# A change to a kernel

A Trainium2 kernel in raw Bass. Each change is traced through the code before it is run; then its result is given, and at the end why.

## The inputs

From the reference program:

~~~python
D_MODEL = 1024
BATCH = 1
SEQ = 1024
DEPTH = 1
GRID_W = 64
EPS = 1e-6
D_MIX = D_MODEL
NA_HEAD_DIM = 64
NA_WIDTH = D_MIX // 2
NA_HEADS = NA_WIDTH // NA_HEAD_DIM
NA_KH = 8
NA_KW = 16
DN_HEAD_DIM = 128
DN_WIDTH = D_MIX - NA_WIDTH
DN_HEADS = DN_WIDTH // DN_HEAD_DIM
DN_CONV = 5
DN_CHUNK = 64
IN_SIZES = (NA_WIDTH,) * 4 + (DN_WIDTH,) * 4 + (DN_HEADS,) * 4
D_IN = sum(IN_SIZES)
MIX_WIDTH = D_MODEL
FNET_WIDTH = MIX_WIDTH // 2
FNET_GROUPS = 4
FNET_GROUP_DIM = FNET_WIDTH // FNET_GROUPS
HEAD_DIM = 64
N_Q_HEADS = (MIX_WIDTH - FNET_WIDTH) // HEAD_DIM
N_KV_HEADS = 2
GQA_GROUP = N_Q_HEADS // N_KV_HEADS
ATTN_WIDTH = N_Q_HEADS * HEAD_DIM
KV_WIDTH = N_KV_HEADS * HEAD_DIM
IN_WIDTH = FNET_WIDTH + ATTN_WIDTH + 2 * KV_WIDTH
D_FF = 2752
AXIS_DIM = HEAD_DIM // 2
ROPE_THETA = 10000.0
Q_BLOCK = 128
_drawn_inputs = setup_inputs
def setup_inputs(seed=0):
    out = dict(first_inputs(seed))
    for name, value in second_inputs(seed + 1).items():
        if name != "x":
            out[name + "_2"] = value
    return out
def setup_inputs(seed=0):
    import zlib
    import numpy as np
    out = dict(_drawn_inputs(seed))
    spreads = {}
    factors = {'norm_w': 4.018,
     'qk_gain_q': 8.0,
     'qk_gain_k': 8.0,
     'rpb': 24.357,
     'dn_norm_w': 6.159,
     'ffn1_norm_2': 2.84,
     'mix_norm_2': 2.731,
     'fnet_b_2': 40.096,
     'q_norm_2': 8.0,
     'k_norm_2': 8.0,
     'ffn2_norm_2': 10.456}
    for name, (base, spread) in spreads.items():
        noise = np.random.default_rng([zlib.crc32(name.encode()), seed]).standard_normal(out[name].shape)
        drawn = base * np.exp(spread * noise) if base else spread * noise
        out[name] = __import__('jax').numpy.asarray(drawn.astype(out[name].dtype))
    for name, factor in factors.items():
        out[name] = (out[name] * factor).astype(out[name].dtype)
    return out
~~~

## The kernel

This version passes the check below. Parts that the changes do not touch are left out, as marked.

~~~python
import itertools
import numpy as np
from contextlib import ExitStack
L = 1024
D = 1024
KC = D // 128
FF = 2752
FT = 22
GROUPS = [4, 4, 4, 4, 3, 3]
EPS = 1e-6
N_INPROJ = 33
NEG = -1.0e30
# ... lines 13 to 25 left out
class Sig:
    def __init__(self, sem, step=1):
        self.sem, self.step, self.n, self.value, self.counting = sem, step, [0], {}, True
    def up(self, key):
        self.n[0] += self.step
        if self.counting:
            assert key not in self.value, key
            self.value[key] = self.n[0]
        return self.sem, self.step
    def note(self, key):
        self.value[key] = self.n[0]
# ... lines 37 to 42 left out
class Hand:
    def __init__(self, e):
        self.e, self.seen = e, {}
    def wait_ge(self, sig, key):
        if self.e is None:
            return
        v = sig.value[key]
        if v > self.seen.get(id(sig.n), 0):
            self.e.wait_ge(sig.sem, v)
            self.seen[id(sig.n)] = v
# ... lines 53 to 58 left out
class Ring:
    def __init__(self, bufs):
        self.bufs, self.at = bufs, {}
        self.again()
    def again(self):
        self.i, self.until = 0, [[] for _ in self.bufs]
    def take(self, key, until):
        i = self.i
        self.i = (i + 1) % len(self.bufs)
        before, self.until[i], self.at[key] = self.until[i], until, i
        return self.bufs[i], before
    def __getitem__(self, key):
        return self.bufs[self.at[key]]
def build(nc, A):
    import concourse.bass as bass
    from concourse import mybir
    F = mybir.dt.float32
# ... lines 76 to 78 left out
    AX = mybir.AxisListType.X
    MUL, ADD, SUB, MAX = ALU.mult, ALU.add, ALU.subtract, ALU.max
    cols, ncst = const_columns()
    top = ExitStack()
# ... lines 83 to 87 left out
    def kinds(name, n):
        s = sig(name)
        more = [s.kind() for _ in range(n - 1)]
        sigs.extend(more)
        return [s] + more
    def dma(name, n=None):
        if n is None:
            return sig("d_" + name, 16)
        return [sig(f"d_{name}{i}", 16) for i in range(n)]
# ... lines 97 to 101 left out
    def sb(stack, shape, dt=F):
        made[0] += 1
        return stack.enter_context(nc.sbuf_tensor(f"t{made[0]}", shape, dt))
# ... lines 105 to 111 left out
    ps = top.enter_context(nc.psum_tensor("ps", [128, 8, 512], F))
    slot = lambda s: ps[:, 2 * s:2 * s + 2, :].rearrange("p a n -> p (a n)")
    cst = sb(top, [128, ncst])
    C = lambda n, i=0, w=1: cst[:, cols[n][0] + i:cols[n][0] + i + w]
    nh = sb(top, [128, 46])
    NH = lambda n, i=0: nh[:, cols[n][0] + i:cols[n][0] + i + 1]
    IDENT = C("ident", 0, 128)
# ... lines 119 to 121 left out
    X = sb(top, [128, KC, L])
    NR, NS, AHEAD = 4, 3, 2
    NW = A["wts"].shape[0]
# ... lines 125 to 130 left out
    beta, G, eg, ed, neg, egl = (sb(gates, [128, 8, 8]) for _ in range(6))
    gt = sb(gates, [128, 8, 64])
    pre = ExitStack()
    na_tab = sb(pre, [128, 23 * 64])
    I_ = Tiles()
    with ExitStack() as st:
        I_.raw, I_.sp = weight_buffers(st)
        I_.H, I_.Lo = sb(st, [128, KC, L], R), sb(st, [128, KC, L], R)
# ... lines 139 to 155 stand in the diff
    D_ = Tiles()
    with ExitStack() as st:
        D_.dm = sb(st, [128, 4, 128])
        D_.R, D_.X, D_.Y, D_.D = ([[sb(st, [128, L]) for _ in range(2)] for _ in range(4)] for _ in range(4))
        D_.k, D_.vt = ([sb(st, [128, L]) for _ in range(4)] for _ in range(2))
        D_.var = [sb(st, [128, 24]) for _ in range(4)]
    gates.close()
    B_ = Tiles()
    bb = ExitStack()
    B_.raw, B_.sp = weight_buffers(bb)
    B_.acc, B_.sq, B_.rs = (sb(bb, [128, L]) for _ in range(3))
    pair = ExitStack()
    B_.H, B_.Lo = sb(pair, [128, KC, L], R), sb(pair, [128, KC, L], R)
# ... lines 169 to 183 left out
    B_.gq = sb(bb, [128, 4, L])
    Q_ = Tiles()
    with ExitStack() as st:
        Q_.cs = sb(st, [128, 2, L])
        Q_.rp = sb(st, [128, 128])
        Q_.big = [B_.acc, B_.sq, B_.rs]
        Q_.raw = sb(st, [128, L])
        Q_.KV = [sb(st, [128, L], R) for _ in range(2)]
        Q_.V = tuple(sb(st, [128, 8, 2, 128], R) for _ in range(2))
        Q_.Q = [tuple(sb(st, [128, L], R) for _ in range(2)) for _ in range(2)]
# ... lines 194 to 200 stand in the diff
        with ExitStack() as s2:
            B2.tmp = [sb(s2, [128, L]) for _ in range(4)]
        F2 = Tiles()
        with ExitStack() as s2:
# ... lines 205 to 208 left out
    def mm3(e, out, a, b, start, stop):
        (ah, al), (bh, bl) = a, b
        e.matmul(out, ah, bh, start=start, stop=False)
        e.matmul(out, ah, bl, start=False, stop=False)
        return e.matmul(out, al, bh, start=False, stop=stop)
    halves = [slice(0, 512), slice(512, 1024)]
    tok = [slice(128 * t, 128 * t + 128) for t in range(8)]
    table = [None]
    def act(e, out, in_, fn, scale=1.0, bias=None):
        if fn in (ACT.Exp, ACT.Ln) and table[0] != "lnexp":
            table[0] = "lnexp"
            e.preload_act_table_set("natural_log_exp_and_others")
        elif fn == ACT.Silu:
            table[0] = "silu"
        if bias is None:
            return e.activation(out, in_, fn, scale=scale)
        return e.activation(out, in_, fn, scale=scale, bias=bias)
    def ts(e, out, a, s1, s2, op0, op1=None):
        if op1 is None:
            return e.tensor_scalar(out, a, s1, None, op0)
        return e.tensor_scalar(out, a, s1, s2, op0, op1)
# ... lines 230 to 236 left out
        for s, key in also:
# ... lines 238 to 247 left out
    def sp_weights(e, w, n):
        if n >= NR and n - NR >= (0 if n < N_INPROJ else N_INPROJ):
            w.wait_ge(w_lo, n - NR)
        e.dma_start(bufs_of(n).raw[n % NR][:], A["wts"][n]).then_inc(*w_load[n % NR].up(n))
    def act_weights(e, w, n):
# ... lines 253 to 255 left out
        T = bufs_of(n)
        act(e, T.sp[n % NS][0][:], T.raw[n % NR][:], ACT.Copy).then_inc(*w_hi.up(n))
    def pool_weights(e, w, n):
        w.wait_ge(w_hi, n)
        T = bufs_of(n)
        hi, lo = T.sp[n % NS]
        e.tensor_tensor(lo[:], T.raw[n % NR][:], hi[:].bitcast(F), SUB).then_inc(*w_lo.up(n))
    def weights_of(n):
        hi, lo = bufs_of(n).sp[n % NS]
        return hi, lo
    def pe_half(e, w, n, out, half, H, Lo, ready, order=tuple(range(KC))):
        hi, lo = weights_of(n)
        w.wait_ge(w_lo, n)
        for i, k in enumerate(order):
            for s, key in ready(k):
                w.wait_ge(s, key)
            a = tok[k]
            m = mm3(e, out[:, halves[half]], (hi[:, a], lo[:, a]), (H[:, k, halves[half]], Lo[:, k, halves[half]]),
                    i == 0, i == KC - 1)
        return m
# ... lines 276 to 282 stand in the diff
                   else "dq" if row < 20 else "dk" if row < 24 else "dv" if row < 28 else "silu")
    kind_of = lambda n: kind.get(n, "")
    normed = lambda n: kind_of(n) in ("norm", "dq", "dk")
    conved = lambda n: kind_of(n) in ("dq", "dk", "dv")
# ... lines 287 to 294 left out
    def pe_inproj(e, w):
# ... lines 296 to 300 left out
        def turn(n, src, size):
            buf, before = aside.take(("turn", n), [(p_tk, n)] if n else [(p_gd, "gt")])
# ... lines 303 to 310 left out
        for n in steps_in:
            if n < N_INPROJ:
                if n >= 3:
                    w.wait_ge(p_y, n - 3)
                ready = lambda k: [(p_hi, k), (p_lo, k)]
                m = pe_half(e, w, n, slot(n % 3), 0, I_.H, I_.Lo, ready)
            if n == 0:
                buf, before = aside.take("x", [(p_var, "x")])
                factor(buf, before)
            if normed(n - 2):
                buf, before = aside.take(("sum", n - 2), [(p_var, n - 2)])
# ... lines 322 to 334 left out
            if n == 3:
                buf, before = aside.take("cum", [(p_gd, "ed")])
# ... lines 337 to 344 left out
            if n == 4:
                buf, before = aside.take("rows", [(p_gd, "rows")])
# ... lines 347 to 359 left out
    def dve_inproj(e, w):
# ... lines 361 to 417 left out
        for n in steps_in:
# ... lines 419 to 427 left out
            if 0 <= m < N_INPROJ:
# ... lines 429 to 441 left out
                if conved(m):
# ... lines 443 to 445 left out
                    before = [b for b in range(m) if conved(b)]
# ... lines 447 to 464 left out
                e.tensor_copy(I_.rows[:], slot(3)[0:64, 0:128]).then_inc(*p_gd.up("rows"))
    def act_inproj(e, w):
# ... lines 467 to 497 left out
        last = last_tk = None
        for n in steps_in:
# ... lines 500 to 512 left out
            if normed(m):
# ... lines 514 to 519 left out
                last = m
            m = n - 2
            if normed(m):
                row = IN_ORDER[m]
                scale, eps = {"norm": (1.0, "eps64") if row < 4 else (1.0 / 64, "eps"), "dq": (128.0, "eps128"),
                              "dk": (1.0, "eps")}[kind_of(m)]
                before = [b for b in range(m) if normed(b)]
# ... lines 527 to 550 left out
    def sp_inproj(e, w):
# ... lines 552 to 557 left out
        for n in steps_in:
# ... lines 559 to 578 left out
            if n == 4:
                w.wait_ge(p_gd, "rows")
                for t in range(8):
                    e.dma_start(grow_d[:, 128 * t:128 * t + 128], I_.rows[8 * t:8 * t + 8, :]).then_inc(
                        *row_store[1].up(t))
            if n == 20:
                w.wait_ge(p_lo, KC - 1)
                w.wait_ge(p_sq, KC - 1)
                for i in range(4):
                    sp_na_input(e, w, 0, i)
                e.dma_start(N_.tab[0][:], A["rpb"][0]).then_inc(*tab_load[0].up(0))
    tile_of = {row: n for n, row in enumerate(IN_ORDER)}
    def sp_na_input(e, w, c, i):
# ... lines 592 to 660 stand in the diff
        kk = (u.k0 - u.base) // 128 + c0 // 128
        n = (min(u.nk, c0 + 512) - c0) // 128
        if n:
# ... lines 664 to 775 stand in the diff
                                                   (na_one, u.c % 2)]
    def na_places(c, x):
        q, k, v, z = N_.raws[c % 2]
        qh, ql, kh, kl = N_.QK[c % 2]
# ... lines 780 to 783 left out
        two = lambda V: V[:].rearrange("p t j (h n) -> p t (j h) n", h=2)[:, :, 0:4:3, :]
        return v.rearrange("p (t j n) -> p t j n", t=8, j=2), two(N_.V[c % 2][0]), two(N_.V[c % 2][1])
    def pe_na(e, w):
        pe_attention(e, w, NA, na_operands, lambda i: None)
    def act_na(e, w):
        def prep(i):
            for c, x in na_prep.get(i, []):
# ... lines 791 to 797 stand in the diff
            for v, z in zip(values_of_head_pair(VH), values_of_head_pair(VL)):
                act(e, v, N_.one[:], ACT.Copy)
                m = act(e, z, N_.zero[:], ACT.Copy)
            m.then_inc(*na_one.up(i))
# ... lines 802 to 840 stand in the diff
    h_load = {n: dma("h" + n, 4) for n in ("k", "vt")}
    q_load, kt_load, z_load, dq_load = dma("dq"), dma("dkt", 3), dma("dz", 2), dma("dq2", 4)
    grow_load, brow_load = dma("grow", 2), dma("brow", 2)
    mask_load, gath, rb_load, wb_store, scat = dma("dm"), dma("gath"), dma("rb"), dma("wb"), dma("scat")
# ... lines 845 to 875 left out
    def pe_delta(e, w):
        def place(r, key, until):
            p, before = r.take(key, until)
# ... lines 879 to 1006 left out
                e.tensor_tensor(D_.R[h][d][:], slots_d["kk", h], D_.R[h][d][:], MUL).then_inc(*d_mt.up((h, d)))
# ... lines 1008 to 1112 left out
        for _ in blocks(0):
# ... lines 1114 to 1122 left out
        for _ in inverse:
# ... lines 1124 to 1309 left out
    W_DFT, W_TAB, W_FNET, W_OUT2, W_FFN2 = W_IN2 + 10, W_IN2 + 11, W_IN2 + 19, W_IN2 + 20, W_IN2 + 28
    def pe_slot(w, key, until):
        p, before = slots.take(key, until)
# ... lines 1313 to 1321 left out
    def pe_tile(e, w, n, T, ready, until, factor=None, order=tuple(range(KC))):
# ... lines 1323 to 1344 left out
        for s, key in ready:
# ... lines 1346 to 1364 left out
        for s, key in ready:
# ... lines 1366 to 1376 left out
        def __init__(self, name, first, T, order, src, stage):
            self.name, self.first, self.T, self.order, self.src, self.stage = name, first, T, order, src, stage
# ... lines 1379 to 1383 left out
        ready = lambda k: [(lo_by(k), (P.name, k))]
# ... lines 1385 to 1433 left out
        def __init__(self, name, first, T, F, stage, after):
            self.name, self.T, self.F, self.stage, self.after = name, T, F, stage, after
            self.plan, self.n_of, self.group_of, self.end_of = [], [], [], []
            self.n, self.i = first, 0
            self.gate_ups(GROUPS[0])
            for g in range(len(GROUPS)):
                if g + 1 < len(GROUPS):
                    self.gate_ups(1)
                self.plan.append(("down", g, self.n))
                self.n += 4
                self.end_of.append(self.n - 1)
                if g + 1 < len(GROUPS):
                    self.gate_ups(GROUPS[g + 1] - 1)
            self.last_up = self.n_of[-1] + 1
            self.group_of = [g for g, k in enumerate(GROUPS) for _ in range(k)]
            self.first_of = [sum(GROUPS[:g]) for g in range(len(GROUPS))]
# ... lines 1450 to 1563 left out
    def pe_mix2(e, w):
        for m in range(10):
            pe_tile(e, w, W_IN2 + m, B_, ready_of("mixn"), [(b_ev, W_IN2 + m)], factor="mixn" if m == 0 else None)
        hi, lo = weights_of(W_DFT)
# ... lines 1568 to 1584 left out
        for t in range(8):
            hi, lo = weights_of(W_TAB + t)
# ... lines 1587 to 1593 left out
        hi, lo = weights_of(W_FNET)
# ... lines 1595 to 1632 left out
    def dve_mix2(e, w):
        for m in range(10):
# ... lines 1635 to 1640 left out
            if m < 4:
                w.wait_ge(m_hi, m)
                e.tensor_tensor(M_.UL[:, m, :], M_.tmp[m % 3][:], M_.UH[:, m, :].bitcast(F),
                                SUB).then_inc(*m_lo.up(m))
        phase_end(e, w, "dve", "mix2a", q2_store, who=("act", "dve", "pool"), also=[(w_used, W_DFT - 1)])
        for t in range(8):
            w.wait_ge(t_hi, t)
            e.tensor_tensor(flat_t(TL, t), slots["t", t], flat_t(TH, t).bitcast(F), SUB).then_inc(*t_lo.up(t))
        for g in range(4):
# ... lines 1650 to 1653 left out
            e.tensor_tensor(y[:, 0:512], M_.cs[g % 2][:], p[:, 512:1024], SUB).then_inc(*g_sub.up(g))
            e.tensor_tensor(y[:, 1023:512:-1], M_.cs[g % 2][:, 1:512], p[:, 513:1024], ADD).then_inc(*g_add.up(g))
            w.wait_ge(t_y5, 0)
            e.tensor_copy(y[:, 512:513], M_.y5[:, 2 * g:2 * g + 1]).then_inc(*g_mid.up(g))
        for g in range(4):
# ... lines 1659 to 1661 left out
            ts(e, y[:], slots["m", g], C("fb", g), None, ADD).then_inc(*g_out.up(g))
    def pool_mix2(e, w):
# ... lines 1664 to 1668 left out
        for g in range(4):
            w.wait_ge(g_hi, g)
            e.tensor_tensor(M_.UL[:, g, :], M_.yb[g % 2][:], M_.UH[:, g, :].bitcast(F), SUB).then_inc(*g_lo.up(g))
    def sp_mix2(e, w):
        for m in range(10):
            sp_next(e, w, W_IN2 + m)
            if m >= 4:
                w.wait_ge(b_ev, W_IN2 + m)
# ... lines 1677 to 1689 stand in the diff
    q_var, q_f0, q_f1, q_n, q_sin, q_add, v_fill, v_lo = kinds("q_dve", 8)
    q_cos, q_lo = kinds("q_pool", 2)
    class Normed:
        def __init__(self, c):
            self.c = c
            self.sq, self.var, self.n = Q_.big0 if c == "k" else Q_.big
            self.raw, self.load = {"k": (Q_.first[0], (first_load[0], 0)), 0: (Q_.first[2], (first_load[2], 2))}.get(
                c, (Q_.raw, (raw_load, c)))
            self.hi, self.lo = Q_.KV if c == "k" else Q_.Q[c % 2]
            self.gain, self.eps, self.scale = ("kn", "eps", 1.0 / 64) if c == "k" else ("qn", "eps64", 1.0)
            self.prev = None if c == "k" else c - 1 if c else None
# ... lines 1701 to 1703 left out
    def gq_place(w, key, until):
        p, before = GQ.sring.take(key, until)
# ... lines 1706 to 1723 left out
    def act_norm(e, w, N, step):
        c = N.c
        if step == 0:
# ... lines 1727 to 1731 left out
            act(e, N.sq[:], N.raw[:], ACT.Square).then_inc(*q_sq.up(c))
        elif step == 2:
            w.wait_ge(q_var, c)
            act(e, N.n[:], N.var[:], ACT.Ln, scale=N.scale, bias=C(N.eps)).then_inc(*q_ln.up(c))
        elif step == 3:
            w.wait_ge(q_ln, c)
            act(e, N.sq[:], N.n[:], ACT.Exp, scale=-0.5).then_inc(*q_rs.up(c))
        elif step == 4:
            w.wait_ge(q_rs, c)
            act(e, N.n[:], N.sq[:], ACT.Square, scale=float(np.sqrt(N.scale))).then_inc(*q_rs2.up(c))
# ... lines 1742 to 1748 stand in the diff
        if step == 1:
            if N.prev is not None:
                w.wait_ge(q_lo, N.prev)
            elif c == 0:
                w.wait_ge(v_one, 0)
            w.wait_ge(q_sum, c)
            e.tensor_copy(N.var[:], GQ.sring["sum", c]).then_inc(*q_var.up(c))
        elif step == 5:
            w.wait_ge(q_rs2, c)
            w.wait_ge(q_var, c)
            e.scalar_tensor_tensor(N.n[:], N.var[:], EPS * 64, N.n[:], ADD, MUL).then_inc(*q_f0.up(c))
        elif step == 6:
            w.wait_ge(q_f0, c)
            e.scalar_tensor_tensor(N.sq[:], N.n[:], -3.0, N.sq[:], ADD, MUL).then_inc(*q_f1.up(c))
        elif step == 7:
            w.wait_ge(q_f1, c)
            e.scalar_tensor_tensor(N.n[:], N.raw[:], NH(N.gain), N.sq[:], MUL, MUL).then_inc(*q_n.up(c))
        elif step == 8:
            w.wait_ge(q_rot, c)
            w.wait_ge(rope_load[0], 0)
            e.tensor_tensor(N.sq[:], GQ.sring["rot", c], sin, MUL).then_inc(*q_sin.up(c))
        elif step == 9:
            w.wait_ge(q_sin, c)
            w.wait_ge(q_cos, c)
            e.tensor_tensor(N.n[:], N.var[:], N.sq[:], ADD).then_inc(*q_add.up(c))
    def pool_norm(e, w, N, step):
# ... lines 1775 to 1779 left out
        elif step == 10:
            w.wait_ge(q_hi, c)
            e.tensor_tensor(N.lo[:], N.n[:], N.hi[:].bitcast(F), SUB).then_inc(*q_lo.up(c))
    def first_norms(e, w, norm, values):
        two = [Normed("k"), Normed(0)]
        for s in range(11):
            for N in two:
                norm(e, w, N, s)
            if s == 0:
                values()
    def norms_between(e, w, norm):
# ... lines 1791 to 1798 stand in the diff
    def pe_gqa(e, w):
        def values():
            p = gq_place(w, "v", [(v_lo, 0)])
            w.wait_ge(first_load[1], 1)
            for t in tok:
                m = e.transpose(p[:, t], Q_.first[1][:, t], IDENT)
            m.then_inc(*v_turn.up(0))
# ... lines 1806 to 1808 left out
    def act_gqa(e, w):
        def values():
            w.wait_ge(v_turn, 0)
            p = GQ.sring["v"].rearrange("p (t f) -> p t f", t=8)
            for j in range(2):
                m = act(e, Q_.V[0][:, :, j, v_cols[j]], p[:, :, v_cols[j]], ACT.Copy)
            m.then_inc(*v_hi.up(0))
# ... lines 1816 to 1824 left out
    def dve_gqa(e, w):
        def values():
            w.wait_ge(v_hi, 0)
            p = GQ.sring["v"].rearrange("p (t f) -> p t f", t=8)
            for j in range(2):
                m = e.tensor_tensor(Q_.V[1][:, :, j, v_cols[j]], p[:, :, v_cols[j]],
                                    Q_.V[0][:, :, j, v_cols[j]].bitcast(F), SUB)
            m.then_inc(*v_lo.up(0))
        e.memset(Q_.big[0][:, 0:512], 1.0)
# ... lines 1834 to 1845 stand in the diff
            e.dma_start(Q_.first[n][:], pj[n]).then_inc(*first_load[n].up(n))
        e.dma_start(Q_.cs[:], A["rope"]).then_inc(*rope_load[0].up(0))
        e.dma_start(Q_.rp[:], A["rperm"]).then_inc(*rope_load[1].up(0))
        for c in range(1, 4):
            if c > 1:
                w.wait_ge(q_n, c - 1)
            e.dma_start(Q_.raw[:], pj[2 + c]).then_inc(*raw_load.up(c))
# ... lines 1853 to 1866 left out
    def sp_final(e, w):
        for k in range(KC):
            w.wait_ge(f_out, k)
            e.dma_start(A["out"][k], B2.fo[k % 4][:]).then_inc(*fo_store[k % 4].up(k))
# ... lines 1871 to 1951 left out
    def sp_all(e, w):
        e.dma_start(cst[:], A["cst"]).then_inc(*consts.up(0))
# ... lines 1954 to 1961 left out
        for i, k in enumerate(OUT1.order):
            w.wait_ge(lo_by(k), (OUT1.name, k))
            e.dma_start(X[:, k, :], A["xT"][k]).then_inc(*reload_in[k].up("again"))
# ... lines 1965 to 1968 left out
        phase_end(e, w, None, "ffn1", **ffn_end(FFN1))
        sp_mix2(e, w)
        phase_end(e, w, None, "mix2", yb_store)
        sp_gqa(e, w)
# ... lines 1973 to 1979 stand in the diff
    with top:
        block = top.enter_context(nc.Block())
        for e, program in ((Idle(), pe_all), (Idle(), act_all), (Idle(), dve_all), (Idle(), pool_all), (Idle(), sp_all)):
            table[0] = None
# ... lines 1984 to 2007 left out
def _layout(inputs):
    f = np.float32
    I = {k: np.asarray(v) for k, v in inputs.items()}
# ... lines 2011 to 2015 left out
    for name, src in (("norm1", I["norm_w"][0]), ("ffn1", I["ffn1_norm_2"]), ("mixn", I["mix_norm_2"]),
                      ("ffn2", I["ffn2_norm_2"]), ("fin", I["final_norm_2"])):
        put(name, src.reshape(8, 128).T)
    two = lambda a: np.concatenate([a, a])[:, None]
# ... lines 2020 to 2057 left out
        for g_, nk in enumerate(GROUPS):
# ... lines 2059 to 2081 left out
    tab = np.concatenate([np.cos(ang) * sc, np.sin(ang) * sc], 1).astype(f).reshape(8, 128, 1024)
# ... lines 2083 to 2089 left out
    rpb = I["rpb"][0]
    c, kc = np.arange(64), np.arange(64)
    lo = np.clip(c - 8, 0, 48)
# ... lines 2093 to 2111 left out
    tok = np.arange(L)
# ... lines 2113 to 2124 left out
    return dict(xT=np.ascontiguousarray(I["x"][0].T).reshape(8, 128, L), cst=cst, wts=wts,
                rpb=tabs.reshape(8, 128, 23 * 64), dmask=dm, rope=rope, rperm=rp, alt=alt)
def kernel(**inputs):
# ... lines 2128 to 2131 left out
    arrays, A = {}, {}
    for name, a in _layout(inputs).items():
        a = np.ascontiguousarray(a)
        arrays[f"in_{name}_dram"] = a
        A[name] = nc.dram_tensor(f"in_{name}_dram", a.shape, _mybir.dt.from_np(a.dtype), kind="ExternalInput").ap()
# ... lines 2137 to 2140 left out
~~~

## The check

Each version is built for the chip and then run in the instruction-level simulator with its race detector on. The run must end, and the outputs must be finite and agree with the reference within bounds. A version can fail by a data race, a semaphore race, a deadlock, NaN or inf, wrong values, a read of memory that it has not written, or a refusal by the build. The simulator fills memory that was never written with NaN and refuses most reads of bytes that still belong to an earlier tile.

## Change 1, to the kernel above

~~~diff
--- before.py
+++ after.py
@@ -139,17 +139,17 @@
         I_.ev = [sb(st, [128, L + 4]) for _ in range(4)]
         I_.cv, I_.t1, I_.t2, I_.t3, I_.rf, I_.tk, I_.rs = (sb(st, [128, L]) for _ in range(7))
         I_.nA, I_.rows = sb(st, [64, 1]), sb(st, [64, 128])
-    def attention_buffers(st, T, pair_keys):
-        T.P = [sb(st, [128, L]) for _ in range(2)]
+    def attention_buffers(st, T, pair_keys, more=()):
+        T.P = [[sb(st, [128, L]) for _ in range(2)], list(more) + [sb(st, [128, L]) for _ in range(3 - len(more))]]
         T.PT = [(sb(st, [128, pair_keys, 256], R), sb(st, [128, pair_keys, 256], R)) for _ in range(2)]
         T.nmx = [sb(st, [128, 2]) for _ in range(4)]
-        T.rec, T.rec2 = sb(st, [128, L]), sb(st, [128, L])
+        T.rec, T.rec2 = sb(st, [128, 512]), sb(st, [128, 512])
     N_ = Tiles()
     with ExitStack() as st:
         N_.raws = [tuple(X[:, 4 + i, :] for i in range(4)), tuple(sb(st, [128, L])[:] for _ in range(4))]
         N_.QK = [tuple(sb(st, [128, L], R) for _ in range(4)) for _ in range(2)]
         N_.V = [tuple(sb(st, [128, 8, 2, 128], R) for _ in range(2)) for _ in range(2)]
-        N_.tab = [na_tab, sb(st, [128, 23 * 64])]
+        N_.tab = [na_tab] + [sb(st, [128, 23 * 64]) for _ in range(3)]
         N_.one, N_.zero = sb(st, [128, 8, 64]), sb(st, [128, 8, 64])
         attention_buffers(st, N_, 6)
     pre.close()
@@ -194,7 +194,7 @@
         with ExitStack() as s3:
             Q_.big0 = [sb(s3, [128, L]) for _ in range(3)]
             Q_.first = [sb(s3, [128, L]) for _ in range(3)]
-        attention_buffers(st, Q_, 8)
+        attention_buffers(st, Q_, 8, (B_.raw[1], B_.raw[2]))
     B2 = Tiles()
     with ExitStack() as st:
         B2.H, B2.Lo = sb(st, [128, KC, L], R), sb(st, [128, KC, L], R)
@@ -276,7 +276,7 @@
     x_in = dma("x", KC)
     store_ev, store_tk, row_store = dma("ev", 4), dma("tk"), dma("row", 2)
     na_park, na_back = dma("park", 4), dma("back", 4)
-    na_load, tab_load = [dma(f"na{i}_", 4) for i in range(2)], dma("tab", 2)
+    na_load, tab_load = [dma(f"na{i}_", 4) for i in range(2)], dma("tab", 4)
     kind = {}
     for n, row in enumerate(IN_ORDER):
         kind[n] = ("gates" if row == 32 else "norm" if row < 8 else "v" if row < 12 else "silu" if row < 16
@@ -592,69 +592,85 @@
         n = tile_of[4 * i + c]
         w.wait_ge(*((store_tk, n) if i == 2 else (store_ev[n % 4], n)))
         e.dma_start(N_.raws[c % 2][i], pj[4 * i + c]).then_inc(*na_load[c % 2][i].up(c))
-    class Unit:
-        def __init__(self, i, c, j, t, nk, k0, base, b0=0):
-            self.i, self.c, self.j, self.t, self.nk, self.k0, self.base, self.b0 = i, c, j, t, nk, k0, base, b0
-            self.h = 2 * c + j
-            self.rows = slice(64 * j, 64 * j + 64)
+    class Pair:
+        def __init__(self, i, c, t, nk, k0, base, b0=0):
+            self.i, self.c, self.t, self.nk, self.k0, self.base, self.b0 = i, c, t, nk, k0, base, b0
             self.banks = range(0, nk, 512)
+            self.last = (i, self.banks[-1])
     class Attention:
-        def __init__(self, T, units, bias, name):
-            self.T, self.units, self.bias = T, units, bias
+        def __init__(self, T, pairs, bias, name):
+            self.T, self.pairs, self.bias = T, pairs, bias
             self.score, self.turn, self.value = (sig(name + n) for n in ("score", "turn", "value"))
             self.top, self.neg, self.lo, self.rec_a, self.rec_b, self.out = kinds(name + "dve", 6)
             self.exp, self.hi, self.ln, self.rec = kinds(name + "act", 4)
             self.sring = ring([slot(0), slot(1)])
             self.tring = ring([ps[:, 4, :], ps[:, 5, :]])
+        def P(self, i, j):
+            return self.T.P[j][i % len(self.T.P[j])]
+    rows_of = lambda j: slice(64 * j, 64 * j + 64)
+    lag = lambda j: 1 + j
     def value_steps(u):
         if u.nk % 128 == 0:
             return [(i, 128, 0, 256) for i in range(u.nk // 128)]
         return [(1, 128, 0, 256), (2, 128, 0, 256), (3, 128, 0, 256), (0, 128, 0, 128), (4, 64, 0, 128),
                 (4, 128, 128, 256), (5, 64, 128, 256)]
     def pe_attention(e, w, S, operands, aside):
-        T, units = S.T, S.units
-        n = len(units)
-        for i in range(n + 2):
+        T, pairs = S.T, S.pairs
+        n = len(pairs)
+        def scores(u):
+            (qh, ql), (kh, kl), _, ready = operands(u)
+            places = [S.sring.take((u.i, j), [(S.top if S.bias else S.exp, (u.i, j))]) for j in range(2)]
+            for _, before in places:
+                for s, key in before:
+                    w.wait_ge(s, key)
+            for s, key in ready:
+                w.wait_ge(s, key)
+            a = tok[u.t]
+            for c in u.banks:
+                b = slice(c, min(u.nk, c + 512))
+                k = slice(u.k0 + b.start, u.k0 + b.stop)
+                for x, (q, kk) in enumerate(((qh, kh), (qh, kl), (ql, kh))):
+                    for j in range(2):
+                        r = rows_of(j)
+                        m = e.matmul(places[j][0][:, b], q[r, a], kk[r, k], start=x == 0, stop=x == 2)
+                        if x == 2 and c == u.banks[-1]:
+                            m.then_inc(*S.score.up((u.i, j)))
+        def transposes(u, j):
+            w.wait_ge(S.exp, (u.i, j))
+            for c0 in u.banks:
+                p, before = S.tring.take((u.i, c0, j), [(S.lo, (u.i, c0, j))])
+                for s, key in before:
+                    w.wait_ge(s, key)
+                for c in range(c0, min(u.nk, c0 + 512), 128):
+                    k = min(128, u.nk - c)
+                    m = e.transpose(p[0:k, c - c0:c - c0 + 128], S.P(u.i, j)[:, c:c + k], IDENT)
+                m.then_inc(*S.turn.up((u.i, c0, j)))
+        def values(two, j):
+            u = pairs[2 * two + 1]
+            _, _, (VH, VL), ready = operands(u)
+            o = ps[:, 6 + j, :]
+            if two >= 2 and two % 2 == 0:
+                w.wait_ge(S.out, (two // 2 - 1, j))
+            for s, key in ready:
+                w.wait_ge(s, key)
+            w.wait_ge(S.lo, u.last + (j,))
+            ph, pl = T.PT[j]
+            q0 = 256 * (two % 2)
+            steps = value_steps(u)
+            for x, (kt, k, a, b) in enumerate(steps):
+                v = u.base // 128 + kt
+                m = mm3(e, o[:, q0 + a:q0 + b], (VH[0:k, v, j, :], VL[0:k, v, j, :]),
+                        (ph[0:k, kt, a:b], pl[0:k, kt, a:b]), x == 0, x == len(steps) - 1)
+            m.then_inc(*S.value.up((two, j)))
+        for i in range(n + 4):
             if i < n:
-                u = units[i]
-                (qh, ql), (kh, kl), _, ready = operands(u)
-                p, before = S.sring.take(i, [(S.top, i)] if S.bias else [(S.exp, i)])
-                for s, key in before + ready:
-                    w.wait_ge(s, key)
-                for c in u.banks:
-                    b = slice(c, min(u.nk, c + 512))
-                    a, k = tok[u.t], slice(u.k0 + b.start, u.k0 + b.stop)
-                    m = mm3(e, p[:, b], (qh[u.rows, a], ql[u.rows, a]), (kh[u.rows, k], kl[u.rows, k]), True, True)
-                m.then_inc(*S.score.up(i))
-            if 1 <= i <= n:
-                u = units[i - 1]
-                w.wait_ge(S.exp, i - 1)
-                for c0 in u.banks:
-                    p, before = S.tring.take((i - 1, c0), [(S.lo, (i - 1, c0))])
-                    for s, key in before:
-                        w.wait_ge(s, key)
-                    for c in range(c0, min(u.nk, c0 + 512), 128):
-                        k = min(128, u.nk - c)
-                        m = e.transpose(p[0:k, c - c0:c - c0 + 128], T.P[(i - 1) % 2][:, c:c + k], IDENT)
-                    m.then_inc(*S.turn.up((i - 1, c0)))
-            if i >= 2 and i % 2:
-                u = units[i - 2]
-                g, two = (i - 2) // 4, (i - 2) // 2
-                _, _, (VH, VL), ready = operands(u)
-                o = ps[:, 6 + g % 2, :]
-                if u.t % 4 == 1 and g >= 2:
-                    w.wait_ge(S.out, g - 2)
-                for s, key in ready:
-                    w.wait_ge(s, key)
-                w.wait_ge(S.lo, (i - 2, u.banks[-1]))
-                ph, pl = T.PT[two % 2]
-                q0 = (u.t % 4 - 1) * 128
-                steps = value_steps(u)
-                for x, (kt, k, a, b) in enumerate(steps):
-                    v = u.base // 128 + kt
-                    m = mm3(e, o[:, q0 + a:q0 + b], (VH[0:k, v, u.j, :], VL[0:k, v, u.j, :]),
-                            (ph[0:k, kt, a:b], pl[0:k, kt, a:b]), x == 0, x == len(steps) - 1)
-                m.then_inc(*S.value.up(two))
+                scores(pairs[i])
+            for j in range(2):
+                two = (i - 3 - j) // 2
+                if i >= 3 + j and (i - 3 - j) % 2 == 0 and two < n // 2:
+                    values(two, j)
+                if 0 <= i - lag(j) < n:
+                    transposes(pairs[i - lag(j)], j)
             aside(i)
     def turned(u, c0, p, ph, pl):
         o = 128 * (u.t % 2)
@@ -664,112 +680,117 @@
             return (p[:, 0:n * 128].rearrange("p (k n) -> p k n", k=n), ph[:, kk:kk + n, o:o + 128],
                     pl[:, kk:kk + n, o:o + 128])
         return p[0:64, 0:128], ph[0:64, kk, o:o + 128], pl[0:64, kk, o:o + 128]
+    def ending_of(S, i, j, after):
+        two = (i - after - 3 - j) // 2
+        if i - after >= 3 + j and (i - after - 3 - j) % 2 == 0 and two % 2 and two < len(S.pairs) // 2:
+            return two // 2
     def act_attention(e, w, S, aside):
-        T, units = S.T, S.units
-        n = len(units)
-        for i in range(n + 7):
-            if i >= 6 and (i - 6) % 4 == 0 and (i - 6) // 4 < n // 4:
-                g = (i - 6) // 4
-                u = units[4 * g]
-                a, c = u.rows, slice(512 * (u.t // 4), 512 * (u.t // 4) + 512)
-                w.wait_ge(S.ln, g)
-                act(e, T.rec[a, c], T.rec[a, c], ACT.Exp, scale=-1.0).then_inc(*S.rec.up(g))
-            if 1 <= i <= n:
-                u = units[i - 1]
-                two = (i - 1) // 2
-                if two >= 2:
-                    w.wait_ge(S.value, two - 2)
-                for c0 in u.banks:
-                    w.wait_ge(S.turn, (i - 1, c0))
-                    src, hi, lo = turned(u, c0, S.tring[i - 1, c0], *T.PT[two % 2])
-                    act(e, hi, src, ACT.Copy).then_inc(*S.hi.up((i - 1, c0)))
+        T, pairs = S.T, S.pairs
+        n = len(pairs)
+        def large(u, j):
+            two = u.i // 2
+            if two >= 1:
+                w.wait_ge(S.value, (two - 1, j))
+            for c0 in u.banks:
+                w.wait_ge(S.turn, (u.i, c0, j))
+                src, hi, lo = turned(u, c0, S.tring[u.i, c0, j], *T.PT[j])
+                act(e, hi, src, ACT.Copy).then_inc(*S.hi.up((u.i, c0, j)))
+        def exps(u, j):
+            b = S.P(u.i, j)[:, 0:u.nk]
+            k = u.i - len(T.P[j])
+            if k >= 0:
+                w.wait_ge(S.turn, pairs[k].last + (j,))
+            w.wait_ge(S.neg, (u.i, j))
+            src = b if S.bias else S.sring[u.i, j][:, 0:u.nk]
+            act(e, b, src, ACT.Exp, bias=T.nmx[(2 * u.i + j) % 4][:, 0:1]).then_inc(*S.exp.up((u.i, j)))
+        for i in range(n + 8):
+            for j in range(2):
+                g = ending_of(S, i, j, 1)
+                if g is not None:
+                    a = rows_of(j)
+                    w.wait_ge(S.ln, (g, j))
+                    act(e, T.rec[a, :], T.rec[a, :], ACT.Exp, scale=-1.0).then_inc(*S.rec.up((g, j)))
+            if 0 <= i - 1 < n:
+                large(pairs[i - 1], 0)
             if i < n:
-                u = units[i]
-                b, nmx = T.P[i % 2][:, 0:u.nk], T.nmx[i % 4]
-                if i >= 2:
-                    u2 = units[i - 2]
-                    w.wait_ge(S.turn, (i - 2, u2.banks[-1]))
-                w.wait_ge(S.neg, i)
-                src = b if S.bias else S.sring[i][:, 0:u.nk]
-                act(e, b, src, ACT.Exp, bias=nmx[:, 0:1]).then_inc(*S.exp.up(i))
-            if i >= 5 and (i - 5) % 4 == 0 and (i - 5) // 4 < n // 4:
-                g = (i - 5) // 4
-                u = units[4 * g + 3]
-                a, b, c = u.rows, slice(64 - 64 * u.j, 128 - 64 * u.j), slice(512 * (u.t // 4), 512 * (u.t // 4) + 512)
-                w.wait_ge(S.value, 2 * g + 1)
-                if g >= 4:
-                    w.wait_ge(S.out, g - 4)
-                act(e, T.rec[a, c], ps[b, 6 + g % 2, :], ACT.Ln).then_inc(*S.ln.up(g))
+                exps(pairs[i], 0)
+            if 0 <= i - 2 < n:
+                large(pairs[i - 2], 1)
+            if i < n:
+                exps(pairs[i], 1)
+            for j in range(2):
+                g = ending_of(S, i, j, 0)
+                if g is not None:
+                    w.wait_ge(S.value, (2 * g + 1, j))
+                    if g:
+                        w.wait_ge(S.out, (g - 1, j))
+                    act(e, T.rec[rows_of(j), :], ps[rows_of(1 - j), 6 + j, :], ACT.Ln).then_inc(*S.ln.up((g, j)))
             aside(i)
     def dve_attention(e, w, S, out, before, aside):
-        T, units = S.T, S.units
-        n = len(units)
-        group = lambda i, d: (i - d) // 4 if i >= d and (i - d) % 4 == 0 and (i - d) // 4 < n // 4 else None
-        def places(g):
-            u = units[4 * g]
-            return (u, u.rows, slice(64 - 64 * u.j, 128 - 64 * u.j), slice(512 * (u.t // 4), 512 * (u.t // 4) + 512),
-                    ps[:, 6 + g % 2, :])
-        for i in range(n + 7):
-            if i < n:
-                u = units[i]
-                p, b, nmx = S.sring[i][:, 0:u.nk], T.P[i % 2][:, 0:u.nk], T.nmx[i % 4]
-                w.wait_ge(S.score, i)
-                if i >= 4:
-                    w.wait_ge(S.exp, i - 4)
-                if S.bias:
-                    if i >= 2:
-                        w.wait_ge(S.turn, (i - 2, units[i - 2].banks[-1]))
-                    for s, key in before(u):
-                        w.wait_ge(s, key)
-                    e.tensor_tensor_reduce(b, p, T.tab[u.h % 2][:, u.b0:u.b0 + u.nk], 1.0, NEG, ADD, MAX,
-                                           nmx[:, 1:2]).then_inc(*S.top.up(i))
-                    w.wait_ge(S.top, i)
-                    ts(e, nmx[:, 0:1], nmx[:, 1:2], -1.0, None, MUL).then_inc(*S.neg.up(i))
-                else:
-                    e.tensor_reduce(nmx[:, 0:1], p, AX, MAX, negate=True).then_inc(*S.neg.up(i))
-            g = group(i, 7)
-            if g is not None:
-                u, a, b, c, o = places(g)
-                w.wait_ge(S.rec_a, g)
-                e.scalar_tensor_tensor(T.rec[a, c], T.rec2[a, c], -2.0, T.rec[a, c], ADD,
-                                       MUL).then_inc(*S.rec_b.up(g))
-            if 1 <= i <= n:
-                u = units[i - 1]
-                for c0 in u.banks:
-                    src, hi, lo = turned(u, c0, S.tring[i - 1, c0], *T.PT[(i - 1) // 2 % 2])
-                    w.wait_ge(S.hi, (i - 1, c0))
-                    e.tensor_tensor(lo, src, hi.bitcast(F), SUB).then_inc(*S.lo.up((i - 1, c0)))
-            g = group(i, 6)
-            if g is not None:
-                u, a, b, c, o = places(g)
-                w.wait_ge(S.rec, g)
-                e.tensor_tensor(T.rec2[a, c], o[b, :], T.rec[a, c], MUL).then_inc(*S.rec_a.up(g))
-            g = group(i, 7)
-            if g is not None:
-                u, a, b, c, o = places(g)
-                w.wait_ge(S.rec_b, g)
-                e.scalar_tensor_tensor(out(u)[a, c], o[a, :], -1.0, T.rec[a, c], MUL, MUL).then_inc(*S.out.up(g))
+        T, pairs = S.T, S.pairs
+        n = len(pairs)
+        def tops(u, j):
+            p, nmx = S.sring[u.i, j][:, 0:u.nk], T.nmx[(2 * u.i + j) % 4]
+            w.wait_ge(S.score, (u.i, j))
+            if u.i >= 2:
+                w.wait_ge(S.exp, (u.i - 2, j))
+            if S.bias:
+                b = S.P(u.i, j)[:, 0:u.nk]
+                k = u.i - len(T.P[j])
+                if k >= 0:
+                    w.wait_ge(S.turn, pairs[k].last + (j,))
+                table_, ready = before(u, j)
+                for s, key in ready:
+                    w.wait_ge(s, key)
+                e.tensor_tensor_reduce(b, p, table_[:, u.b0:u.b0 + u.nk], 1.0, NEG, ADD, MAX,
+                                       nmx[:, 1:2]).then_inc(*S.top.up((u.i, j)))
+                w.wait_ge(S.top, (u.i, j))
+                ts(e, nmx[:, 0:1], nmx[:, 1:2], -1.0, None, MUL).then_inc(*S.neg.up((u.i, j)))
+            else:
+                e.tensor_reduce(nmx[:, 0:1], p, AX, MAX, negate=True).then_inc(*S.neg.up((u.i, j)))
+        def small_part(u, j):
+            for c0 in u.banks:
+                src, hi, lo = turned(u, c0, S.tring[u.i, c0, j], *T.PT[j])
+                w.wait_ge(S.hi, (u.i, c0, j))
+                e.tensor_tensor(lo, src, hi.bitcast(F), SUB).then_inc(*S.lo.up((u.i, c0, j)))
+        for i in range(n + 8):
+            for j in range(2):
+                if i < n:
+                    tops(pairs[i], j)
+                if 0 <= i - lag(j) < n:
+                    small_part(pairs[i - lag(j)], j)
+                g = ending_of(S, i, j, 1)
+                if g is not None:
+                    a, o = rows_of(j), ps[:, 6 + j, :]
+                    c = slice(512 * (g % 2), 512 * (g % 2) + 512)
+                    w.wait_ge(S.rec, (g, j))
+                    e.tensor_tensor(T.rec2[a, :], o[rows_of(1 - j), :], T.rec[a, :], MUL).then_inc(*S.rec_a.up((g, j)))
+                    w.wait_ge(S.rec_a, (g, j))
+                    e.scalar_tensor_tensor(T.rec[a, :], T.rec2[a, :], -2.0, T.rec[a, :], ADD,
+                                           MUL).then_inc(*S.rec_b.up((g, j)))
+                    w.wait_ge(S.rec_b, (g, j))
+                    e.scalar_tensor_tensor(out(g // 2)[a, c], o[a, :], -1.0, T.rec[a, :], MUL,
+                                           MUL).then_inc(*S.out.up((g, j)))
             aside(i)
     def values_of_head_pair(V):
         return [V[:, :, j, 64 * (1 - j):64 * (1 - j) + 64] for j in range(2)]
-    na_units = []
+    na_pairs = []
     for c_ in range(4):
-        for j_ in range(2):
-            for t_ in range(8):
-                if t_ < 2:
-                    nk_, k0_, b0_ = 512, 0, (7 - 2 * t_ - 1) * 64
-                elif t_ >= 6:
-                    nk_, k0_, b0_ = 512, 512, (8 - 2 * t_ + 7 - 1) * 64
-                else:
-                    nk_, k0_, b0_ = 576, (2 * t_ - 4) * 64, 14 * 64
-                na_units.append(Unit(len(na_units), c_, j_, t_, nk_, k0_, [0, 0, 256, 512][t_ // 2], b0_))
-    NA = Attention(N_, na_units, True, "na_")
+        for t_ in range(8):
+            if t_ < 2:
+                nk_, k0_, b0_ = 512, 0, (7 - 2 * t_ - 1) * 64
+            elif t_ >= 6:
+                nk_, k0_, b0_ = 512, 512, (8 - 2 * t_ + 7 - 1) * 64
+            else:
+                nk_, k0_, b0_ = 576, (2 * t_ - 4) * 64, 14 * 64
+            na_pairs.append(Pair(len(na_pairs), c_, t_, nk_, k0_, [0, 0, 256, 512][t_ // 2], b0_))
+    NA = Attention(N_, na_pairs, True, "na_")
     na_fill, na_one, na_hi, na_lo, na_gate = sig("na_fill"), sig("na_one"), sig("na_hi0"), sig("na_lo0"), sig("na_gate")
-    last_unit = lambda c: 16 * c + 15
+    last_pair = lambda c: 8 * c + 7
     na_prep = {-1: [(0, "q"), (0, "k"), (0, "v")]}
     for c_ in range(1, 4):
-        na_prep[16 * (c_ - 1) + 7] = [(c_, "q"), (c_, "k")]
-        na_prep[16 * (c_ - 1) + 8] = [(c_, "v")]
+        na_prep[8 * (c_ - 1) + 4] = [(c_, "q"), (c_, "k")]
+        na_prep[8 * (c_ - 1) + 5] = [(c_, "v")]
     def na_operands(u):
         qh, ql, kh, kl = N_.QK[u.c % 2]
         return (qh, ql), (kh, kl), N_.V[u.c % 2], [(na_lo, (u.c, "q")), (na_lo, (u.c, "k")), (na_lo, (u.c, "v")),
@@ -791,7 +812,7 @@
                 src, hi, lo = na_places(c, x)
                 w.wait_ge(na_load[c % 2]["qkv".index(x)], c)
                 if c >= 2:
-                    w.wait_ge(*((NA.value, last_unit(c - 2) // 2) if x == "v" else (NA.score, last_unit(c - 2))))
+                    w.wait_ge(*((NA.value, (4 * (c - 2) + 3, 1)) if x == "v" else (NA.score, (last_pair(c - 2), 1))))
                 act(e, hi, src, ACT.Copy).then_inc(*na_hi.up((c, x)))
         w.wait_ge(na_fill, 0)
         for i, (VH, VL) in enumerate(N_.V):
@@ -802,39 +823,42 @@
         prep(-1)
         act_attention(e, w, NA, prep)
     def pool_na(e, w):
-        for i in range(-1, len(na_units) + 7):
+        for i in range(-1, len(na_pairs) + 8):
             for c, x in na_prep.get(i, []):
                 src, hi, lo = na_places(c, x)
                 w.wait_ge(na_hi, (c, x))
                 e.tensor_tensor(lo, src, hi.bitcast(F), SUB).then_inc(*na_lo.up((c, x)))
-            if i >= 22 and (i - 22) % 16 == 0:
-                c = (i - 22) // 16
-                w.wait_ge(NA.out, 4 * c + 3)
+            if i >= 14 and (i - 14) % 8 == 0:
+                c = (i - 14) // 8
+                for j in range(2):
+                    w.wait_ge(NA.out, (2 * c + 1, j))
                 w.wait_ge(na_load[c % 2][3], c)
                 e.tensor_tensor(X[:, c, :], X[:, c, :], N_.raws[c % 2][3], MUL).then_inc(*na_gate.up(c))
     def dve_na(e, w):
         e.memset(N_.one[:], 1.0)
         e.memset(N_.zero[:], 0.0).then_inc(*na_fill.up(0))
-        dve_attention(e, w, NA, lambda u: X[:, u.c, :], lambda u: [(tab_load[u.h % 2], u.h)], lambda i: None)
+        dve_attention(e, w, NA, lambda c: X[:, c, :],
+                      lambda u, j: (N_.tab[(2 * u.c + j) % 4], [(tab_load[(2 * u.c + j) % 4], 2 * u.c + j)]),
+                      lambda i: None)
     def sp_na(e, w):
+        def table_in(h):
+            if h >= 4:
+                w.wait_ge(NA.top, (last_pair((h - 4) // 2), h % 2))
+            e.dma_start(N_.tab[h % 4][:], A["rpb"][h]).then_inc(*tab_load[h % 4].up(h))
         def park(c):
             w.wait_ge(na_gate, c)
             e.dma_start(na_d[c], X[:, c, :]).then_inc(*na_park[c].up(c))
+        table_in(1)
         for c in range(1, 4):
-            for h in (2 * c - 1, 2 * c):
-                if h >= 2:
-                    w.wait_ge(NA.top, 8 * (h - 2) + 7)
-                e.dma_start(N_.tab[h % 2][:], A["rpb"][h]).then_inc(*tab_load[h % 2].up(h))
-                if h == 2 * c - 1:
-                    for i in range(4):
-                        if c >= 2:
-                            w.wait_ge(na_gate, c - 2)
-                            w.wait_ge(na_lo, (c - 2, "v"))
-                        sp_na_input(e, w, c, i)
-                    if c >= 2:
-                        park(c - 2)
-        w.wait_ge(NA.top, 8 * 5 + 7)
-        e.dma_start(N_.tab[1][:], A["rpb"][7]).then_inc(*tab_load[1].up(7))
+            for i in range(3):
+                if c >= 2:
+                    w.wait_ge(na_lo, (c - 2, "qkv"[i]))
+                sp_na_input(e, w, c, i)
+            table_in(2 * c)
+            table_in(2 * c + 1)
+            if c >= 2:
+                park(c - 2)
+            sp_na_input(e, w, c, 3)
         park(2)
         park(3)
     HD = [(h, d) for h in range(4) for d in range(2)]
@@ -1677,13 +1701,13 @@
                 e.dma_start(pj[m - 4], M_.tmp[m % 3][:]).then_inc(*q2_store[m % 3].up(m))
         phase_end(e, w, None, "mix2a", q2_store, who=("act", "dve", "pool"), also=[(w_used, W_DFT - 1)])
         e.dma_start(M_.y5[:, 0:2], A["alt"]).then_inc(*alt_load.up(0))
-        for n in range(W_DFT, W_FNET + 1):
+        for n in range(W_DFT, W_FNET - 1):
             sp_next(e, w, n)
         for g in range(4):
             w.wait_ge(g_out, g)
             e.dma_start(mixd2[g], M_.yb[g % 2][:]).then_inc(*yb_store[g % 2].up(g))
-    gqa_units = [Unit(16 * c + 8 * j + t, c, j, t, 1024, 0, 0) for c in range(4) for j in range(2) for t in range(8)]
-    GQ = Attention(Q_, gqa_units, False, "gq_")
+    gqa_pairs = [Pair(8 * c + t, c, t, 1024, 0, 0) for c in range(4) for t in range(8)]
+    GQ = Attention(Q_, gqa_pairs, False, "gq_")
     first_load, rope_load, raw_load = dma("gf", 3), dma("rope", 2), dma("gr")
     q_sum, q_rot, v_turn = kinds("q_pe", 3)
     q_sq, q_ln, q_rs, q_rs2, q_hi, v_one, v_hi = kinds("q_act", 7)
@@ -1742,7 +1766,7 @@
         elif step == 10:
             w.wait_ge(q_add, c)
             if c != "k" and c >= 2:
-                w.wait_ge(GQ.score, last_unit(c - 2))
+                w.wait_ge(GQ.score, (last_pair(c - 2), 1))
             act(e, N.hi[:], N.n[:], ACT.Copy).then_inc(*q_hi.up(c))
     def dve_norm(e, w, N, step):
         c = N.c
@@ -1791,8 +1815,9 @@
         later = {c: Normed(c) for c in range(1, 4)}
         def between(i):
             for c in range(1, 4):
-                if 0 <= i - (16 * c - 13) <= 5:
-                    for s in (2 * (i - (16 * c - 13)), 2 * (i - (16 * c - 13)) + 1):
+                k = i - (8 * c - 7)
+                if 0 <= k <= 5:
+                    for s in (2 * k, 2 * k + 1):
                         norm(e, w, later[c], s)
         return between
     v_cols = [slice(64 * j, 64 * j + 64) for j in range(2)]
@@ -1834,12 +1859,12 @@
         e.memset(Q_.big[1][:, 0:512], 0.0).then_inc(*v_fill.up(0))
         first_norms(e, w, dve_norm, values)
         phase_end(e, w, "dve", "gqa0", **gqa_end)
-        dve_attention(e, w, GQ, lambda u: B_.gq[:, u.c, :], None, norms_between(e, w, dve_norm))
+        dve_attention(e, w, GQ, lambda c: B_.gq[:, c, :], None, norms_between(e, w, dve_norm))
     def pool_gqa(e, w):
         first_norms(e, w, pool_norm, lambda: None)
         phase_end(e, w, "pool", "gqa0", **gqa_end)
         between = norms_between(e, w, pool_norm)
-        for i in range(len(gqa_units)):
+        for i in range(len(gqa_pairs)):
             between(i)
     def sp_gqa(e, w):
         for n in range(3):
@@ -1973,7 +1998,7 @@
         phase_end(e, w, None, "gqa")
         for k in range(4):
             e.dma_start(B2.tmp[k][:], mixd2[k]).then_inc(*mix_in[k].up("in"))
-        for n in range(W_OUT2, NW):
+        for n in range(W_FNET - 1, NW):
             sp_next(e, w, n)
         phase_end(e, w, None, "ffn2", **ffn_end(FFN2))
         sp_final(e, w)
~~~

### Trace

1. Hunks in order.
 - `attention_buffers`: `T.P` becomes two lists (2 buffers for j=0, 3 for j=1, `more` filling the second). `rec` and `rec2` shrink to 512 columns, and `N_.tab` grows to 4.
 - GQA receives `B_.raw[1]`, `B_.raw[2]` as P buffers. `tab_load` has 4 semaphores.
 - `Unit` becomes `Pair`. Scores use slots 0/1 (banks 0-3), transposes banks 4/5, values bank `6 + j`. The PE, ACT and DVE attention loops are rewritten, with `lag(j)`.
 - NA: `na_prep`, the waits for rewriting QK and V, the pool gate, SP table and input order.
 - `sp_mix2` stops at `W_FNET - 2`; the last loop starts at `W_FNET - 1`. GQA pairs and norm timing change.

2. Space. NA adds three P (12288 B) and two tables (11776 B), less 4096 B for rec. The printed tiles, the small `nmx` aside, are X 32768, na_tab 5888, raws 16384, QK 32768, V 32768, three tabs 17664, one/zero 4096, PT 24576, P 20480, rec 4096 and gates 3584: 195072 B plus constants, against about 212992 B. GQA gains one P (4096 B) and loses 4096 B of rec, so its total does not move.

3. Score matmuls. For a bank, j=0 uses rows 0-63 and j=1 rows 64-127 alternately. Could two row tiles meet in one bank? `places[0]` and `places[1]` are two consecutive takes of a two-slot ring, hence banks {0,1} and {2,3}, never the same. Each bank gets `start=x == 0` then two adds, and no other start falls in that bank in between, so the PSUM flag rules in the Trainium skill (PSUM) are met. The increment sits on x==2 of the last bank, and PE matmuls complete in program order, so (i,0) then (i,1) hold.

4. PE indices. Values j=0 run at i=3,5,...,33 on pairs 1,3,...,31; j=1 at i=4,...,34. Pair 1, j=0, is transposed at i=2 and its `lo` is made at DVE i=2. Pair 1, j=1, is transposed at i=3 with `lo` at DVE i=3. Both precede their reads at i=3 and i=4. `range(n + 4)` reaches 35, enough.

5. One PT per head: is it overwritten early? `large` for pair 2 waits `S.value, (0, j)`. For j=0, ACT i=3 waits a value that PE issues at i=3 before `transposes(pairs[2], 0)`; for j=1 both are at i=4. No cycle, and the small part waits `S.hi`, thus follows the same value. The 576-key steps begin with kt=1 over columns 0:256, so the start covers the region as before.

6. P reuse. j=0 has two buffers: pair i waits turn of pair i-2, issued at PE i-1. j=1 has three: it waits pair i-3, also issued at i-1. In NA the DVE writes P and waits the same turn. `nmx[(2i+j)%4]` is reused after `exp (i-2, j)`. These close.

7. Cross-engine cycle in a middle iteration, i=6. PE scores(6) need top or exp of pair 5, from iteration 5. DVE does tops(6,0), then small(5,0), which needs ACT large(5,0), which needs PE transposes(5,0) at i=6; that needs exp(5,0). ACT exps(6,0) needs neg(6,0), already issued. PE transposes(4,1) may need `lo` of (5,·,0), next on DVE. ACT large(4,1), then exps(6,1) needs neg(6,1), after small(5,0). Each dependency points to something earlier.

8. Endings. For g=0, j=0: ACT Ln at i=5 after value (1,0); Exp at i=6; DVE multiplies at i=6; PE values two=2 at i=7 waits `S.out, (0, 0)`. For j=1 every number is one higher. Last: g=7, j=1 gives Ln at 34 and output at 35, inside `range(n + 8)`. `rec` has only 512 columns now: Ln of g waits `out (g-1, j)`, which followed rec_a and rec_b, so rec and rec2 are both free. The destination is `out(g // 2)` half `g % 2`: g=3 is chunk 1, tokens 512-1023, correct.

9. NA inputs. The old `na_gate` wait is removed for q, k, v. Each now waits `na_lo (c-2, x)`, whose writer followed `na_hi`, so both readers are done. z comes after `park(c - 2)`, which waits `na_gate`, its reader. For QK, c=2 waits score (7,1); V waits value (3,1), the last value of chunk 0.

10. Tables. h goes to `h % 4`; chunk 1 uses 2 and 3, chunk 2 uses 0 and 1. h=4 waits top (7,0) and h=5 top (7,1); h=6 waits (15,0). Both the overwrite and the earlier wait on `tab_load[0]` are covered by top. Table 0 is still loaded in `sp_inproj`.

11. SP order for a cycle. c=2: loads q,k,v; tables 4,5; park(0). Gate 0 is at pool i=14, after prep 12,13, whose inputs are already loaded. c=3 inputs follow park(0), while ACT wants them at i=20; gate 1 at 22 is after that prep. z2 is loaded before gate 2 at 30. The last gate, c=3, is at i=38, inside the range to 39.

12. GQA norms: c=1 at i=1..6, c=2 at 9..14, c=3 at 17..22. c=2 writes `Q[0]` at 14 after `GQ.score (7,1)`. A norm take turns the ring by one; at i=1 "sum" takes the slot of (1,0). Pair 2 then takes the other slot for j=0 and this slot for j=1 after the sum's stated reader. Lookup is by key, so parity does not matter. SP reloads `Q_.raw` only after `q_n`.

13. Are raw[1] and raw[2] free in GQA? Tiles: 33 + 8 + 68 gives `W_IN2` = 109, `W_FNET` = 128, `W_OUT2` = 129. The body of `sp_next` is left out. If it loads tile `n + 6`, the old loop would load up to 134, the last two in raws 1 and 2; the new one ends at sp_next(126), loading 132 in raw 0. Tiles 133 and 134 then load after `phase_end(e, w, None, "gqa")`. The choice of buffers fits this exactly. Whether ACT splits 133 before GQA, which would hang, is not printed.

14. `gq` operands are also left out; the new code reads only `i`, `c`, `t`, `b0`, `last` and key ranges from a `Pair` in printed lines.

15. Weighing: no printed line gives a race, a cycle or a space refusal. The riskiest new access is P in `B_.raw[1]` and `B_.raw[2]`, closed by `for n in range(W_DFT, W_FNET - 1)` together with the loads resumed after GQA. The remaining risk is a hang if hidden split code runs ahead of those loads. The forecast is a pass.

Verdict before the run: it passes the check (chance of passing: 77 in 100).

### Result

The version passed the check.

## Why change 1 passed

A near version deadlocked:

~~~text
DeadlockException: Deadlock detected!
simulate(): machine quiescent with 45 timeline(s) still parked — deadlock:
  core 0 I-15062: parked on SemWait { wait: SyncWait { sync_type: semaphore, id: 154, ant_name: Some("na_value"), wait_mode: sem_ge_imm, wait_value: Some(5), wait_reg: None }, receive_overhead_ns: 4 }
  core 0 I-17893: parked on SemWait { wait: SyncWait { sync_type: semaphore, id: 156, ant_name: Some("na_act"), wait_mode: sem_ge_imm, wait_value: Some(37), wait_reg: None }, receive_overhead_ns: 7 }
[cut]
~~~

From that version to this one:

~~~diff
--- before.py
+++ after.py
@@ -758,23 +758,18 @@
                 if i < n:
                     tops(pairs[i], j)
-                g = ending_of(S, i, j, 2)
+                if 0 <= i - lag(j) < n:
+                    small_part(pairs[i - lag(j)], j)
+                g = ending_of(S, i, j, 1)
                 if g is not None:
                     a, o = rows_of(j), ps[:, 6 + j, :]
+                    c = slice(512 * (g % 2), 512 * (g % 2) + 512)
+                    w.wait_ge(S.rec, (g, j))
+                    e.tensor_tensor(T.rec2[a, :], o[rows_of(1 - j), :], T.rec[a, :], MUL).then_inc(*S.rec_a.up((g, j)))
                     w.wait_ge(S.rec_a, (g, j))
                     e.scalar_tensor_tensor(T.rec[a, :], T.rec2[a, :], -2.0, T.rec[a, :], ADD,
                                            MUL).then_inc(*S.rec_b.up((g, j)))
-                if 0 <= i - lag(j) < n:
-                    small_part(pairs[i - lag(j)], j)
-                if g is not None:
-                    c = slice(512 * (g % 2), 512 * (g % 2) + 512)
                     w.wait_ge(S.rec_b, (g, j))
                     e.scalar_tensor_tensor(out(g // 2)[a, c], o[a, :], -1.0, T.rec[a, :], MUL,
                                            MUL).then_inc(*S.out.up((g, j)))
-                g = ending_of(S, i, j, 1)
-                if g is not None:
-                    a = rows_of(j)
-                    w.wait_ge(S.rec, (g, j))
-                    e.tensor_tensor(T.rec2[a, :], ps[rows_of(1 - j), 6 + j, :], T.rec[a, :],
-                                    MUL).then_inc(*S.rec_a.up((g, j)))
             aside(i)
     def values_of_head_pair(V):
~~~

The fragile place is the early return of a value bank. In pair iteration 7, PE waits `w.wait_ge(S.out, (two // 2 - 1, j))`, here `out (0, 0)`, before it issues value (2, 0). ACT's `large` for pair 6 waits that value, and the DVE `small_part` of pair 6 waits ACT's `hi`.

The passing code emits the whole ending under `ending_of(S, i, j, 1)`. `out (0, 0)` is therefore issued in DVE iteration 6, after pair 5's small part and ahead of pair 6's.

The near version split the ending. The `S.out` instruction waited for `ending_of(S, i, j, 2)`, iteration 7, and stood after `small_part(pairs[6], 0)`. That closes DVE, ACT, PE, DVE.

The message fits by count. `na_value` 5 is value (2, 0), after (0,0), (0,1), (1,0), (1,1). ACT's increments on the shared counter `na_act` reach 36 with `rec (0, 1)`, so 37 is `hi` of pair 6, j=0. The message does not name the engines or the PE wait on `out`; these follow from the code. The deciding rule comes from the code: each engine runs its own program in order, so an increment placed behind a wait that depends on it never comes.

On a chip. No chip run of this version is shown, and a pass in the simulator leaves that open.

The trace in hindsight. The forecast was right. Step 8 decided it: it places the multiply at i=6 and PE's wait on `out (0, 0)` at i=7. It did not join this to ACT's wait on value (2, 0) for pair 6. Step 7 ran i=6 without the ending, so the cycle one iteration later was never tested, and step 15 named the P buffers as the riskiest place. Step 13 rested on left-out lines (`sp_next`, the ACT split), and steps 12 and 14 on left-out norm and operand lines. The result settles these doubts for the simulator: there was no hang from split code running ahead of the loads of tiles 133 and 134. The space recount in step 2, 195072 B, holds.

To carry over. When a software-pipelined attention loop gives each head one transpose buffer and one value bank, trace the first iteration where that bank is reused. Check that the instruction freeing it is issued before any wait on its engine that depends, through the other engines, on the next value.
